# A change to a kernel

A Trainium2 kernel in raw Bass. Each change is traced through the code before it is run; then its result is given, and at the end why.

## The inputs

From the reference program:

~~~python
D_MODEL = 1024
BATCH = 1
SEQ = 512
DEPTH = 1
BLOCK = 128
EPS = 1e-6
MLA_HEADS = 8
MLA_NOPE = 64
MLA_ROPE = 32
MLA_V = 64
MLA_KV_RANK = 256
ROPE_THETA = 10000.0
DIL_PATTERNS = ((128, 1), (512, 4), (2048, 16))
N_DIL_GROUPS = 3
DIL_HEADS = 8
DIL_HEAD_DIM = 64
N_EXPERT_GROUPS = 4
EXPERTS_PER_GROUP = 8
N_EXPERTS = N_EXPERT_GROUPS * EXPERTS_PER_GROUP
TOP_K_EXPERT = 2
D_FF_EXPERT = 256
MLA_Q_COLS = MLA_HEADS * (MLA_NOPE + MLA_ROPE)
DIL_COLS = 3 * N_DIL_GROUPS * DIL_HEADS * DIL_HEAD_DIM
GATE_COLS = 2 * D_MODEL
IN_COLS = MLA_Q_COLS + MLA_KV_RANK + MLA_ROPE + DIL_COLS + GATE_COLS
DEPTH_2 = 2
HEAD_DIM = 64
MOBA_HEADS = 8
SB_HEADS = 8
MOBA_WIDTH = MOBA_HEADS * HEAD_DIM
SB_WIDTH = SB_HEADS * HEAD_DIM
ATTN_IN = 3 * (MOBA_WIDTH + SB_WIDTH)
ATTN_OUT = MOBA_WIDTH + SB_WIDTH
MOBA_BLOCK = 256
MOBA_TOPK = 3
MOBA_Q_CHUNK = 32
SB_Q_BLOCK = 128
ROPE_THETA_2 = 500000.0
ROPE_DIMS = HEAD_DIM // 4
GDN_HEADS = 8
GDN_HEAD_DIM = 128
GDN_CONV = 4
def setup_inputs(seed=0):
    out = dict(first_inputs(seed))
    for name, value in second_inputs(seed + 1).items():
        if name != "x":
            out[name + "_2"] = value
    return out
def setup_inputs(seed=0):
    import zlib
    import numpy as np
    out = dict(_drawn_inputs(seed))
    spreads = {}
    factors = {'norm_attn': 4.388,
     'b_gate': 8.0,
     'norm_ckv': 5.895,
     'q_norm_mla': 8.0,
     'k_norm_mla': 8.0,
     'q_norm_dil': 8.0,
     'k_norm_dil': 5.146,
     'b_router_group': 59.16,
     'b_router_expert': 21.522,
     'norm_mix_g_2': 3.19,
     'norm_ffn_g_2': 13.592,
     'gdn_norm_g_2': 26.694,
     'norm_ffn': 5.57}
    for name, (base, spread) in spreads.items():
        noise = np.random.default_rng([zlib.crc32(name.encode()), seed]).standard_normal(out[name].shape)
        drawn = base * np.exp(spread * noise) if base else spread * noise
        out[name] = jnp.asarray(drawn.astype(out[name].dtype))
    for name, factor in factors.items():
        out[name] = (out[name] * factor).astype(out[name].dtype)
    return out
~~~

## The kernel

This version passes the check below. Parts that the changes do not touch are left out, as marked.

~~~python
from contextlib import ExitStack
import numpy as np
import concourse.bass as bass
from concourse import mybir
F32 = mybir.dt.float32
F32R = mybir.dt.float32r
I32 = mybir.dt.int32
U32 = mybir.dt.uint32
ALU = mybir.AluOpType
ACT = mybir.ActivationFunctionType
AX = mybir.AxisListType
P = 128
S = 512
NT = S // P
D = 1024
KD = D // P
EPS = 1e-6
NEG = -1e30
MLA_H, NOPE, ROPE, MLA_V, KV_RANK = 8, 64, 32, 64, 256
MLA_D = NOPE + ROPE
# ... lines 21 to 44 left out
def constants():
# ... lines 46 to 60 left out
    half, half2 = ROPE // 2, ROPE2 // 2
    f1 = np.float32(10000.0) ** (-np.arange(half, dtype=np.float32) / np.float32(half))
    f2 = np.float32(500000.0) ** (-np.arange(half2, dtype=np.float32) * np.float32(2.0) / np.float32(ROPE2))
    parts = {
# ... lines 65 to 83 left out
        "slot": np.tile(np.arange(P), (P, 1)),
    }
    at, n, out = {}, 0, []
    for name, a in parts.items():
        a = np.asarray(a, np.float32)
        at[name] = (n, a.shape[1])
# ... lines 90 to 93 left out
    out, at = {}, 0
# ... lines 95 to 101 left out
ROWS = offsets([("qmla", MLA_D), ("kmla", MLA_D), ("b_rg", N_GRP), ("b_re", NE), ("a_log", H), ("dt_bias", H)])
class Count:
    def __init__(self, k, engine, name, staged=True):
        self.k, self.engine, self.n, self.base = k, engine, 0, 0
# ... lines 106 to 108 left out
    def one(self):
        self.n += 1
        self.k.recent[self.engine] = (self.sem, self.n)
        return self.sem, 1
    def at(self, i):
        return self.sem, self.base + i
    def last(self):
        return self.sem, self.n
class Chunk:
    def __init__(self, slot, kt, n, src):
        self.slot, self.src, self.kt = slot, src, kt
        self.prev, self.freed = slot.held, []
        self.w = slot.buf[:, 0:kt * n].rearrange("p (k n) -> p k n", k=kt)
        slot.count += 16
        self.ready = (slot.sem, slot.count)
        slot.held = self
# ... lines 125 to 127 left out
        self.held = self
        self.freed = list(marks)
class Weights:
    def __init__(self, slots):
        self.slots = slots
    def plan(self, w, c0, n, kt=KD, k0=0):
        slot = self.slots.pop(0)
# ... lines 135 to 149 left out
class Kernel:
# ... lines 151 to 153 left out
        self.counts, self.recent = [], {}
        self.squared = Count(self, "ACT", "squared")
# ... lines 156 to 168 left out
        self.h_root = Count(self, "ACT", "h_root")
        self.h_inv = Count(self, "DVE", "h_inv")
        self.h_wide = Count(self, "PE", "h_wide")
# ... lines 172 to 212 left out
        self.summed = Count(self, "PE", "summed")
# ... lines 214 to 226 left out
        self.bank = [ctx.enter_context(nc.psum_tensor(f"bank{i}", [P, 512], F32)) for i in range(8)]
# ... lines 228 to 230 left out
        self.scr = [self.sb(f"scratch{i}", [P, 512]) for i in range(13)]
# ... lines 232 to 234 left out
    def semaphore(self, name):
# ... lines 236 to 260 left out
        for engine in (nc.scalar, nc.vector, nc.gpsimd):
# ... lines 262 to 273 left out
    def const(self, name, rows=P):
        a, n = self.at_[name]
        first = self.at_["dist0"][0]
        if a >= first:
            a -= first
            return self.mixed[:, 0, :][0:rows, a:a + n]
        return self.consts[0:rows, a:a + n]
# ... lines 281 to 285 left out
    both = (k.mixed[:, row:row + 4, :].rearrange("p a t -> p (a t)"), k.arena[:, 0:4 * S])
# ... lines 287 to 290 left out
def load_weights_sp(k, chunks):
    sp = k.nc.sync
    for ch in chunks:
        for mark in ch.prev.freed:
            sp.wait_ge(*mark)
        sp.dma_start(ch.w, ch.src).then_inc(ch.slot.sem, 16)
# ... lines 297 to 302 left out
def split_lo_dve(k, u):
# ... lines 304 to 307 left out
    u.chunk.freed = [k.lo.last()]
def split_lo_pool(k, u):
# ... lines 310 to 313 left out
    u.chunk.freed = [k.pool_lo.last()]
# ... lines 315 to 322 left out
def plan_blocks(k, w, c0, n, first=0):
    return [Block(k, first + u, k.weights.plan(w, c0, n, kt=2, k0=2 * u), 2 * u, n) for u in range(KD // 2)]
# ... lines 325 to 331 left out
def block_lo_dve(k, b):
    dve = k.nc.vector
    dve.wait_ge(*b.hi_ready)
    dve.tensor_tensor(b.lo, b.chunk.w, b.hi.bitcast(F32), ALU.subtract).then_inc(*k.block_lo.one())
    b.ready = k.block_lo.last()
    b.chunk.freed = [b.ready]
def block_lo_pool(k, b):
# ... lines 339 to 342 left out
    b.chunk.freed = [b.ready]
# ... lines 344 to 352 left out
    for kk in range(b.kt):
        mm = block_rows_pe(k, b, kk, bank, tokens, b.k0 + kk == KD - 1)
# ... lines 355 to 362 left out
        for kk in range(b.kt):
# ... lines 364 to 383 left out
    for kk in range(KD):
        pe.wait_ge(*k.h_hi.at(kk + 1))
        for x, bank in ((u, banks[0]), (v, banks[1])):
# ... lines 387 to 391 left out
        for x, bank in ((u, banks[0]), (v, banks[1])):
# ... lines 393 to 397 left out
    for kk in range(KD):
# ... lines 399 to 403 left out
    for kk in range(KD):
        pe.matmul(bank[:], u.lo[:, kk, :], act[0][:, kk, :], start=False, stop=False)
    for kk in range(KD):
        pe.wait_ge(*k.scaled.at(kk + 1))
        mm = pe.matmul(bank[:], u.hi[:, kk, :], act[1][:, kk, :], start=False, stop=kk == KD - 1)
    mm.then_inc(*k.product.one())
def split_product_pe(k, u, act, bank, first=True, last=True, rows=None):
    pe = k.nc.tensor
    pe.wait_ge(*low_mark(k, u))
    for kk in range(u.kt):
        if rows and rows(kk):
            pe.wait_ge(*rows(kk))
        pe.matmul(bank[:], u.hi[:, kk, :], act[0][:, kk, :], start=first and kk == 0, stop=False)
        pe.matmul(bank[:], u.hi[:, kk, :], act[1][:, kk, :], start=False, stop=False)
        mm = pe.matmul(bank[:], u.lo[:, kk, :], act[0][:, kk, :], start=False, stop=last and kk == u.kt - 1)
    mm.then_inc(*k.product.one())
FOLDED = 3
def first_norm(k, gain, arrived, blocks):
    act, pe, dve = k.nc.scalar, k.nc.tensor, k.nc.vector
    for kk in range(KD):
# ... lines 424 to 432 left out
    groups = [2 * n for n in range(FOLDED)] + list(range(2 * FOLDED, KD))
    for kk in groups:
        pe.wait_ge(*(k.totalled.at(kk // 2 + 1) if kk < 2 * FOLDED else k.exped.at(kk + 1)))
        for i in range(NT):
            mm = pe.matmul(k.bank[3][:, i:i + 1], k.scr[kk][:, i * P:(i + 1) * P], k.warm[:, 0:1],
                           start=kk == 0 and i == 0, stop=kk == KD - 1, skip_group_check=True)
    mm.then_inc(*k.summed.one())
    pe.wait_ge(k.consts_in, 16)
    norm_root_act(k, k.summed.at(1))
# ... lines 442 to 446 left out
    norm_inverse_dve(k)
    norm_spread_pe(k)
    block_lo_dve(k, blocks[0])
    norm_rows_dve(k, gain, None, k.h)
def tail(row, n):
    return row[:, n * (S // 2):(n + 1) * (S // 2)]
def fold_act(k, j, first=0):
# ... lines 454 to 456 left out
    slot = k.scr[10 if j == 0 else 11 + j % 2]
    if j == KD - 1:
        act.wait_ge(*k.folded.at(j - 2))
        for n in range(2):
            act.wait_ge(*k.tail_added.at(n + 1))
            act.activation(tail(slot, n), tail(k.xT[:, j, :], n), ACT.Square).then_inc(*k.tail_squared.one())
        return
    act.wait_ge(*k.added.at(first + j + 1))
    if j >= 3:
        act.wait_ge(*k.folded.at(j - 2))
    act.activation(slot[:], k.xT[:, j, :], ACT.Square).then_inc(*k.squared.one())
# ... lines 468 to 478 left out
def fold_sums_pe(k, lead=None):
# ... lines 480 to 482 left out
    for i in range(NT):
        pe.matmul(k.bank[5][:, i:i + 1], k.scr[10][:, i * P:(i + 1) * P], k.const("ones")[:, 0:1], start=i == 0,
                  stop=False, skip_group_check=True)
    for i in range(NT):
        if i % 2 == 0:
            pe.wait_ge(*tails[i // 2])
        mm = pe.matmul(k.bank[5][:, i:i + 1], k.scr[11 + (KD - 1) % 2][:, i * P:(i + 1) * P], k.const("ones")[:, 0:1],
                       start=False, stop=True, skip_group_check=True)
    mm.then_inc(*k.h_sum.one())
def fill_pe(k, bank, n):
    for _ in range(n):
        k.nc.tensor.matmul(bank[:, 0:2 * P], k.const("ident"), k.consts[:, 0:2 * P], start=True, stop=True)
def norm_spread_pe(k, fill=3):
    pe = k.nc.tensor
    pe.wait_ge(*k.h_inv.at(1))
    for i in range(NT):
        mm = pe.matmul(k.bank[7][:, i * P:(i + 1) * P], k.roots[:, i:i + 1].to_broadcast([P, P]), k.const("ident"),
                       start=True, stop=True)
    mm.then_inc(*k.h_wide.one())
    fill_pe(k, k.bank[4], fill)
def root_table_act(k):
    k.nc.scalar.activation(k.early[:], k.eps[:], ACT.Sqrt).then_inc(*k.act_step.one())
def norm_root_act(k, ready, sums=None):
    act = k.nc.scalar
    if ready:
        act.wait_ge(*ready)
    sums = sums or k.bank[3]
    act.activation(k.roots[:], sums[:, 0:NT], ACT.Sqrt, bias=k.eps[:, 0:1], scale=1.0 / D).then_inc(*k.h_root.one())
def norm_shift_act(k, shift, split, used=None):
    act = k.nc.scalar
    for kk in range(KD):
        act.wait_ge(*k.h_rows.at(kk + 1))
        if used:
            act.wait_ge(*used[kk])
        if shift is None:
            act.copy(split[0][:, kk, :], k.scr[5 + kk % 4][:]).then_inc(*k.h_hi.one())
        else:
            act.activation(split[0][:, kk, :], k.scr[5 + kk % 4][:], ACT.Identity, bias=shift(kk)
                           ).then_inc(*k.h_hi.one())
# ... lines 522 to 532 stand in the diff
            h = k.scr[5 + kk % 4][:] if split else k.hT[:, kk, :]
            dve.scalar_tensor_tensor(out=h, in0=k.xT[:, kk, :], scalar=gain(kk), in1=inv[:], op0=ALU.mult,
                                     op1=ALU.mult).then_inc(*k.h_rows.one())
        if split and kk > 0:
            j = kk - 1
            dve.wait_ge(*k.h_hi.at(j + 1))
            if shift is None:
                dve.tensor_tensor(split[1][:, j, :], k.scr[5 + j % 4][:], split[0][:, j, :].bitcast(F32), ALU.subtract
                                  ).then_inc(*k.h_lo.one())
                continue
            dve.scalar_tensor_tensor(out=split[1][:, j, :], in0=k.scr[5 + j % 4][:], scalar=shift(j),
                                     in1=split[0][:, j, :].bitcast(F32), op0=ALU.add, op1=ALU.subtract
                                     ).then_inc(*k.h_lo.one())
def norm(k, gain):
    fill_pe(k, k.bank[0], 2)
    norm_root_act(k, None, k.bank[5])
    norm_inverse_dve(k)
# ... lines 550 to 564 stand in the diff
        self.freed = [None] * len(units)
        self.hi, self.lo, self.used = [], [], []
        self.sums = [k.scr[2], k.scr[9]]
    def close(self, k):
        self.squares = k.folded.at(KD - 2), [k.tail_squared.at(n + 1) for n in range(2)]
        self.ended = k.product.last()
        self.added = k.added.last()
def lead_row_act(k, lead, j):
# ... lines 573 to 576 left out
    act.activation(lead.h[0][:, j, :], k.xT[:, j, :], ACT.Identity, scale=lead.gain(j)).then_inc(*k.lead_hi.one())
    lead.hi.append(k.lead_hi.last())
def lead_row_dve(k, lead, j):
# ... lines 580 to 584 left out
    dve.scalar_tensor_tensor(out=lead.h[1][:, j, :], in0=k.xT[:, j, :], scalar=lead.gain(j),
# ... lines 586 to 588 left out
def lead_split_act(k, lead, n):
    act, u = k.nc.scalar, lead.units[n]
    act.wait_ge(*u.chunk.ready)
    act.wait_ge(*(lead.freed[n] or lead.ended))
    act.copy(u.hi[:], u.chunk.w).then_inc(*k.lead_split.one())
    u.high = k.lead_split.last()
def lead_split_dve(k, lead, n):
# ... lines 596 to 599 left out
    u.chunk.freed.append(u.low)
def lead_split_pool(k, lead, n):
# ... lines 602 to 605 left out
    u.chunk.freed.append(u.low)
def lead_bias_pool(k, lead, n):
# ... lines 608 to 617 left out
    for half, dst in ((0, out), (4, other)):
        pool.tensor_tensor(dst, w[:, half:half + 4, :], lead.shift(slice(half, half + 4)).unsqueeze(2).to_broadcast([P, 4, P]),
                           ALU.mult).then_inc(*(step.one() if half == 0 else k.lead_summed.one()))
    lead.units[n].chunk.freed.append(k.lead_summed.last())
# ... lines 622 to 628 left out
    lead.summed = k.lead_summed.last()
def lead_pe(k, lead, banks):
    pe, act = k.nc.tensor, lead.h
    pairs = list(zip(lead.units[0:2], banks))
    pe.wait_ge(*lead.added)
    for kk in range(KD):
        pe.wait_ge(*lead.hi[kk])
        for x, bank in pairs:
# ... lines 637 to 641 left out
        for x, bank in pairs:
# ... lines 643 to 650 left out
        if kk == 2:
            norm_spread_pe(k, 0)
    pe.wait_ge(*lead.summed)
    for n in range(2):
        mm = pe.matmul(k.bank[5][:, 8 + n:9 + n], lead.sums[n][:, 0:P], k.const("ones")[:, 0:1], start=True, stop=True)
    mm.then_inc(*k.lead_turned.one())
def lead_norm(k, lead, banks, between=()):
# ... lines 658 to 661 left out
    norm_inverse_dve(k)
    lead_pe(k, lead, banks)
    norm_root_act(k, k.h_sum.at(1), k.bank[5])
# ... lines 665 to 669 left out
    norm_shift_act(k, lead.shift, lead.h, lead.used)
    k.nc.scalar.copy(k.scr[4][:], k.bank[7][:]).then_inc(*k.lead_wide.one())
    norm_rows_dve(k, lead.gain, lead.shift, lead.h)
# ... lines 673 to 677 left out
    for kk in range(KD):
# ... lines 679 to 682 left out
        mm = pe.matmul(bank[:], u.hi[:, kk, :], act[1][:, kk, :], start=False, stop=kk == KD - 1)
    mm.then_inc(*k.product.one())
def split_norm(k, gain, shift, split, units):
    k.pool_units = 1
    fill_pe(k, k.bank[0], 2)
    norm_root_act(k, None, k.bank[5])
# ... lines 689 to 691 left out
    norm_shift_act(k, shift, split)
    for u in units[2:4]:
        split_hi_act(k, u)
    norm_inverse_dve(k)
    norm_spread_pe(k)
    split_lo_dve(k, units[0])
    norm_rows_dve(k, gain, shift, split)
# ... lines 699 to 706 left out
def head_root_act(k, t, heads, width):
# ... lines 708 to 710 left out
    act.activation(ss, ss, ACT.Sqrt, bias=k.eps[:, 0:1], scale=1.0 / width).then_inc(*k.rooted.one())
# ... lines 712 to 716 left out
def head_scale_dve(k, t, src, heads, width, out, factor=None):
# ... lines 718 to 720 left out
    if factor is None:
        dve.reciprocal(ss, ss).then_inc(*k.inverted.one())
    else:
        dve.reciprocal(ss, ss).then_inc(*k.dve_step.one())
# ... lines 725 to 742 left out
class Job:
    def __init__(self, tile, h, query, keys, scale, values, negmax, den, slope=None, mask=None):
        self.slope, self.mask = slope, mask
        self.tile, self.h, self.query, self.keys, self.scale = tile, h, query, keys, scale
        self.values, self.negmax, self.den = values, negmax, den
# ... lines 748 to 752 left out
def heads_attention_pe(k, jobs):
    pe = k.nc.tensor
    for s in range(len(jobs) + 7):
# ... lines 756 to 771 left out
        if 0 <= t < len(jobs) and t % 2 == 1:
# ... lines 773 to 778 left out
            for b in range(i + 1):
                for odd in range(2):
                    mm = pe.matmul(bank[odd * HD:(odd + 1) * HD, a * P:(a + 1) * P], jobs[t - 1 + odd].values[b],
# ... lines 782 to 794 left out
    at = slice(i * P, (i + 1) * P)
    k.nc.scalar.copy(pair[0][:, 0:4, at], k.mixed[:, 0:4, at]).then_inc(*k.shifted.one())
def split_tile_dve(k, pair, i):
    at = slice(i * P, (i + 1) * P)
# ... lines 799 to 844 left out
def heads_attention_dve(k, jobs, out, pair=None):
    dve = k.nc.vector
    for s in range(len(jobs) + 7):
# ... lines 848 to 860 left out
        if 0 <= t < len(jobs) and jobs[t].h == H - 1:
            i = jobs[t].tile
            dve.wait_ge(*k.exped.at(t + 1))
            dve.reciprocal(k.den[:, i, :], k.den[:, i, :]).then_inc(*k.inverted.one())
# ... lines 865 to 927 left out
def attention_dve(k, jobs, out, other):
    dve = k.nc.vector
    for s in range(len(jobs) + 7):
        if s % 2 == 1:
            next(other, None)
        if s < len(jobs):
# ... lines 934 to 936 left out
            dve.tensor_tensor_reduce(out=k.bank[s % 3][:, 0:j.n], in0=k.bank[s % 3][:, 0:j.n], in1=dist,
                                     scale=-slope, scalar=-NEG, op0=ALU.add, op1=ALU.min, accum_out=j.negmax
# ... lines 939 to 956 left out
        self.layer, self.c, self.acc, self.half = layer, c, acc, None
# ... lines 958 to 960 left out
def modulation_load_pool(k, p):
# ... lines 962 to 964 left out
    pool.dma_start(p.chunk.w, p.chunk.src).then_inc(p.chunk.slot.sem, 16)
# ... lines 966 to 990 left out
        p.chunk.freed = [k.pool_summed.last()]
# ... lines 992 to 999 left out
    for kk in range(KD // 2, KD):
# ... lines 1001 to 1007 left out
    p.half = k.mod_half.last()
# ... lines 1009 to 1015 left out
    for kk in range(1, KD):
# ... lines 1017 to 1020 left out
    p.chunk.freed = [k.mod_summed.last()]
# ... lines 1022 to 1030 left out
        mm = pe.matmul(k.bank[7][:, p.c * n + j:p.c * n + j + 1], acc[:, j * P:(j + 1) * P],
                       k.const("ones")[:, 0:1], start=True, stop=True)
# ... lines 1033 to 1047 left out
    for kk in range(KD):
        nc.sync.dma_start(k.xT[:, kk, :], io["xT"][kk * P:(kk + 1) * P, :]).then_inc(k.x_in[kk], 16)
    nc.sync.dma_start(k.consts[:], io["consts"][:, 0:k.at_["dist0"][0]]).then_inc(k.consts_in, 16)
def setup_late_sp(k):
    nc, io = k.nc, k.io
    first = k.at_["dist0"][0]
# ... lines 1054 to 1066 left out
def setup_dve(k):
    dve = k.nc.vector
    dve.memset(k.eps[:], EPS).then_inc(*k.angled.one())
# ... lines 1070 to 1089 left out
    k.eps, k.kgain, k.early = k.sb("eps", [P, 1]), k.sb("kgain", [P, 1]), k.sb("early", [P, 1])
# ... lines 1091 to 1174 left out
def dilated_project_act(k, g, blocks, queries, kt, v):
    act = k.nc.scalar
    for t in range(48 + 1):
# ... lines 1178 to 1189 left out
        if n is not None and n < 8:
            part, i = n // 4, n % 4
            act.wait_ge(*k.turned.at(n + 1))
            src, gain = k.bank[n][:].rearrange("p (a t) -> p a t", a=4), columns(k.col[("qdil", "kdil")[part]], g)
# ... lines 1194 to 1199 left out
            else:
                act.activation(kt[:, :, i * P:(i + 1) * P], src, ACT.Identity, scale=gain).then_inc(*k.gained.one())
# ... lines 1202 to 1217 left out
def mod_slot(k, buf, i):
    return Slot(buf, k.semaphore(f"mod_weights{i}_in"), k.recent.values())
PIECES = (0, 6, 15, 24)
def dilated(k, plans, after):
# ... lines 1222 to 1236 left out
    for g in range(GROUPS):
        blocks = plans[g]
        first, behind = PIECES[g:g + 2]
# ... lines 1240 to 1288 left out
        mm = pe.transpose(k.bank[3][0:DIL_H, i * P:(i + 1) * P], coef[:, i * DIL_H:(i + 1) * DIL_H], k.const("ident"))
# ... lines 1290 to 1292 left out
        at = (2 * NT + i) * DIL_H
        mm = pe.matmul(k.bank[2][:, at:at + DIL_H], t8[:, 2, i * P:(i + 1) * P], eye, start=True, stop=True)
# ... lines 1295 to 1304 left out
        bank = k.bank[(0, 1, 3, 4)[i]]
# ... lines 1306 to 1323 left out
def combine_dve(k, outs, t8, e, coef):
# ... lines 1325 to 1348 left out
    dve.reciprocal(low, low).then_inc(*k.dve_step.one())
# ... lines 1350 to 1401 left out
    half = ROPE // 2
# ... lines 1403 to 1407 left out
def mla_project_act(k, blocks, q, krope, ckv_t):
    act = k.nc.scalar
    for t in range(48 + 9):
# ... lines 1411 to 1427 left out
        if n is not None and n >= 8:
            i = n - 8
            act.wait_ge(*k.turned.at(n + 1))
            for j in range(2):
                act.activation(ckv_t[:, j, i * P:(i + 1) * P], k.bank[i][:, j * P:(j + 1) * P], ACT.Identity,
                               scale=columns(k.col["norm_ckv"], j)).then_inc(*k.gained.one())
# ... lines 1434 to 1480 left out
    ch.freed = [k.projected.last()]
def mla_keys_act(k, v, kt, krope, bias):
    act = k.nc.scalar
    act.activation(k.scr[12][:, 0:NT * ROPE], krope.rearrange("p a n -> p (a n)"), ACT.Square).then_inc(*k.exped.one())
    for s in range(8 + 4):
# ... lines 1486 to 1491 left out
        if 0 <= t < 8:
# ... lines 1493 to 1496 left out
            act.activation(ss, ss, ACT.Sqrt, bias=bias[:, t % 4:t % 4 + 1], scale=1.0 / MLA_D).then_inc(*k.rooted.one())
        t = s - 4
        if t >= 0:
# ... lines 1500 to 1502 left out
            act.activation(kt[0:MLA_D, t // 4 * 4:t // 4 * 4 + 4, t % 4 * P:(t % 4 + 1) * P],
                           k.bank[4 + t % 2][0:MLA_D, :].rearrange("p (a t) -> p a t", a=4), ACT.Identity,
                           scale=k.kgain[0:MLA_D, :]).then_inc(*k.act_copied.one())
def mla_keys_dve(k, bias):
# ... lines 1507 to 1512 left out
    dve.tensor_reduce(bias, heads_of(k.scr[12][:, 0:NT * ROPE], NT), AX.X, ALU.add).then_inc(*k.dve_step.one())
    dve.wait_ge(*k.dve_step.last())
    dve.tensor_scalar(bias, bias, 1.0 / MLA_D, EPS, ALU.mult, ALU.add).then_inc(*k.merged.one())
# ... lines 1516 to 1527 left out
def mla_keys_pool(k, krope):
    pool = k.nc.gpsimd
    half = ROPE // 2
    turned, tmp = heads_of(k.scr[11][:, 0:NT * ROPE], NT), k.scr[8]
    view = lambda i: heads_of(tmp[:, i * NT * half:(i + 1) * NT * half], NT)
    gain = k.row["kmla"][:, NOPE:].unsqueeze(1).to_broadcast([P, NT, ROPE])
    pool.tensor_tensor(turned, krope, gain, ALU.mult).then_inc(*k.pool_step.one())
# ... lines 1535 to 1557 left out
    for kk in range(KD):
        sp.dma_start(k.xT[:, kk, :], k.io["xT"][kk * P:(kk + 1) * P, :]).then_inc(back, 16)
    return back, 16 * KD
def mla(k, blocks, latent):
# ... lines 1562 to 1574 left out
    bias = k.scr[7][:, 0:NT]
# ... lines 1576 to 1588 left out
    heads_attention_act(k, jobs, first=plan.units[:MERGE_AHEAD])
# ... lines 1590 to 1609 left out
    for kk in range(KD):
# ... lines 1611 to 1613 left out
    for kk in range(KD):
# ... lines 1615 to 1617 left out
def add_residual_dve(k, bank, j, gate, halved=None):
# ... lines 1619 to 1732 left out
class Step:
    def __init__(self, pair, j, slot, units, wait_out):
        self.pair, self.j, self.slot, self.units, self.wait_out = pair, j, slot, units, wait_out
# ... lines 1736 to 1768 left out
def swiglu_act(k, steps, hid, lead, following):
    act = k.nc.scalar
    pairs = 0
    for s in range(len(steps)):
# ... lines 1773 to 1783 left out
        if steps[s].pair:
            st, g = steps[s], k.scr[pairs % 2]
            if lead and pairs == 0:
                act.wait_ge(*k.lead_scaled.at(1))
                act.activation(g[:], g[:], ACT.Silu, bias=k.lead_bias[:, 0:1]).then_inc(*k.rooted.one())
# ... lines 1789 to 1796 left out
            act.copy(hid[0][:, st.slot, :], g[:]).then_inc(*k.gained.one())
# ... lines 1798 to 1871 left out
def swiglu(k, plan, gain, shift, lead=None, following=None):
# ... lines 1873 to 1887 left out
        following.freed = [k.product.at(plan.count - 3), k.product.at(plan.count - 2)] + following.freed[2:]
# ... lines 1889 to 1905 left out
        i, half = n // 2, n % 2
# ... lines 1907 to 1915 left out
        i, half = n // 2, n % 2
# ... lines 1917 to 1919 left out
def router_pe(k, r):
# ... lines 1921 to 1923 left out
    for kk in range(KD):
        pe.wait_ge(*k.h_rows.at(kk + 1))
        mm = pe.matmul(k.bank[3][0:nl, :], k.router[:, kk, :], k.hT[:, kk, :], start=kk == 0, stop=kk == KD - 1)
# ... lines 1927 to 1930 left out
        mm = pe.transpose(k.bank[4][:, i * nl:(i + 1) * nl], k.scr[8][0:nl, i * P:(i + 1) * P],
                          k.const("ident", nl)[:, 0:nl])
# ... lines 1933 to 1938 left out
        mm = pe.matmul(tally[0:NE, 0:1], r.both[:, i, :], k.const("ones")[:, 0:1], start=i == 0, stop=i == NT - 1)
    mm.then_inc(*k.scored.one())
    mm = pe.matmul(rank[:, 0:NT * NE], k.const("before"), r.both.rearrange("p t e -> p (t e)"), start=True, stop=False,
                   skip_group_check=True)
    for j in range(NT - 1):
        later = rank[:, (j + 1) * NE:NT * NE].rearrange("p (t e) -> p t e", e=NE)
        mm = pe.matmul(later, k.const("ones"), r.both[:, j:j + 1, :].to_broadcast([P, NT - 1 - j, NE]), start=False,
                       stop=j == NT - 2, skip_group_check=True)
    mm.then_inc(*k.finished.one())
    pe.wait_ge(*k.reduced.at(1))
    before = k.const("before", NE)[:, 0:NE]
# ... lines 1950 to 1959 left out
        mm = pe.matmul(k.bank[7][:, 0:NPAIR], r.in_slot[:, n, :], r.in_tile[:, n, :], start=n == 0, stop=n == 2 * NT - 1)
    mm.then_inc(*k.weighed.one())
def router_act(k, r, tiles):
    act = k.nc.scalar
    act.activation(k.early[:], k.eps[:], ACT.Exp).then_inc(*k.act_step.one())
# ... lines 1965 to 1971 left out
def router_dve(k, r):
# ... lines 1973 to 1978 left out
    first = ROWS["b_rg"][0]
    bias = k.rows[:, first:first + nl].unsqueeze(1).to_broadcast([P, NT, nl])
# ... lines 1981 to 2029 left out
    dve.reciprocal(stat[:, 3, :], stat[:, 3, :]).then_inc(*step.one())
# ... lines 2031 to 2036 left out
    first, later = tmp[:, 0, :], tmp[:, 1, :]
# ... lines 2038 to 2059 left out
    dve.tensor_tensor(r.place, r.place, first.unsqueeze(1).to_broadcast([P, NT, NE]), ALU.add).then_inc(*step.one())
# ... lines 2061 to 2086 left out
class Routes:
    def __init__(self, L):
# ... lines 2089 to 2096 left out
        self.both = self.take(NT * NE).rearrange("p (t e) -> p t e", t=NT)
# ... lines 2098 to 2101 left out
        self.blocks = self.take(11 + NOVER)
# ... lines 2103 to 2108 left out
        self.xb = [self.take(D) for _ in range(3)]
        self.xbT = [self.take(D) for _ in range(2)]
        self.yb = [self.take(D) for _ in range(3)]
    def take(self, n, dt=None):
        a = self.L[:, self.used:self.used + n]
        self.used += n
        return a if dt is None else a.bitcast(dt)
class Load:
    def __init__(self, slot, w, kt, block):
        self.slot, self.prev, self.freed = slot, slot.held, []
        self.flat = slot.buf[:, 0:2048]
# ... lines 2120 to 2124 left out
        if self.late:
            slot.late_count += 16
            self.sem, self.ready = slot.late_sem, (slot.late_sem, slot.late_count)
        else:
            slot.count += 16
            self.sem, self.ready = slot.sem, (slot.sem, slot.count)
        slot.held = self
# ... lines 2132 to 2141 left out
def plan_load(k, slots, name, kt, block):
    slot = slots.pop(0)
    slots.append(slot)
    return Load(slot, k.io[name], kt, block)
def experts_sp(k, loads):
    sp = k.nc.sync
    for ld in loads:
        for mark in ld.prev.freed:
            sp.wait_ge(*mark)
        sp.dma_start(ld.flat, ld.src).then_inc(ld.sem, 16)
def experts_pool(k, r, order, late):
# ... lines 2153 to 2156 left out
    for s in range(-2, NPAIR + 4):
# ... lines 2158 to 2169 left out
        for ld in late.get(s, ()):
            for mark in ld.prev.freed:
# ... lines 2172 to 2179 left out
def experts_pe(k, r, pairs):
    pe = k.nc.tensor
    fill_pe(k, k.bank[7], 10)
    for s in range(NPAIR + 3):
# ... lines 2184 to 2195 left out
        if 0 <= p < NPAIR:
# ... lines 2197 to 2200 left out
            for bank, loads, done in ((k.bank[2], pairs[p].gate, k.projected), (k.bank[3], pairs[p].up, k.scored)):
# ... lines 2202 to 2209 left out
                for ld in loads:
                    ld.freed = [done.last()]
# ... lines 2212 to 2221 left out
        if 0 <= p < NPAIR:
# ... lines 2223 to 2235 left out
            for ld in pairs[p].down:
                ld.freed = [k.weighed.last()]
# ... lines 2238 to 2281 left out
            dve.wait_ge(*k.product.at(p + 1))
            if p >= 3:
                dve.wait_ge(k.tile_out[p % 3], 16 * (p // 3))
            dve.tensor_copy(r.yb[p % 3][:, 0:512], k.bank[5][:]).then_inc(*k.dve_copied.one())
def collect_pool(k, r, pairs):
    pool = k.nc.gpsimd
    for i in range(NT):
        for n in range(2):
# ... lines 2290 to 2297 stand in the diff
            dve.wait_ge(*k.gained.at(i + 1))
            dve.scalar_tensor_tensor(out=a, in0=a, scalar=r.stat[:, 4, i:i + 1], in1=b, op0=ALU.mult, op1=ALU.add
                                     ).then_inc(*k.merged.one())
        if i >= 1:
            j = i - 1
            for half in range(2):
                x = k.xT[:, 4 * half:4 * half + 4, j * P:(j + 1) * P]
# ... lines 2305 to 2310 stand in the diff
    act = k.nc.scalar
    root_table_act(k)
    for i in range(NT + 1):
        if i < NT:
            b = pairs[i][1]
            act.wait_ge(k.collected[i], 32)
# ... lines 2317 to 2338 stand in the diff
            if i >= 2:
                pe.wait_ge(*k.added.at(2 * (i - 2) + half + 1))
            for q in range(4):
                mm = pe.transpose(collect_bank(k, i, half)[:, q * P:(q + 1) * P],
                                  pairs[i][0][:, (4 * half + q) * P:(4 * half + q + 1) * P], k.const("ident"))
            mm.then_inc(*k.turned.one())
        if i >= 1:
            collect_sums_pe(k, i - 1)
    collect_sums_pe(k, NT - 1)
def open_moe(k):
    k.open_area()
    marks = list(k.recent.values())
# ... lines 2351 to 2353 left out
    for i, slot in enumerate(k.expert_slots):
        slot.late_sem, slot.late_count = k.semaphore(f"late_weights{i}_in"), 0
    k.routes = Routes(k.sb("moe", [P, MOE_WIDTH]))
    a = k.at_["slot"][0]
# ... lines 2358 to 2361 left out
def moe(k):
    r, slots = k.routes, list(k.expert_slots)
# ... lines 2364 to 2367 left out
    k.collected = [k.semaphore(f"collected{i}") for i in range(NT)]
# ... lines 2369 to 2380 left out
        if s >= 2:
            planned += pairs[s - 2].plan_down(k, slots)
        loads += [ld for ld in planned if not ld.late]
        late[s - 1] = [ld for ld in planned if ld.late]
    experts_pe(k, r, pairs)
    experts_act(k, r)
    experts_dve(k, r)
    experts_pool(k, r, order, late)
# ... lines 2389 to 2395 stand in the diff
    collect_dve(k, r, pairs)
    collect_pe(k, pairs)
    collect_act(k, r, pairs)
    k.close_area()
TOKEN_PARTS = (0, 1, 2, 5)
def groups_project_pe(k, blocks, wide):
    pe = k.nc.tensor
    tokens = lambda i: slice(i * P, (i + 1) * P)
    first_blocks_pe(k, blocks[:4], k.bank[0:4], tokens)
    for t in range(16, 64):
# ... lines 2406 to 2410 left out
        if n is not None and n < 8:
# ... lines 2412 to 2418 left out
        for kk in range(KD):
# ... lines 2420 to 2425 left out
def groups_project_act(k, blocks, va, qb, kb, vb):
    act = k.nc.scalar
    for t in range(64 + 32 + 1):
# ... lines 2429 to 2431 left out
        if n is not None:
# ... lines 2433 to 2439 left out
        if t > 64 and t % 4 == 0:
            m = t // 4 - 17
            act.wait_ge(*k.projected.at(16 + m + 1))
            act.activation((qb, kb)[m // 4][:, m % 4, :], k.bank[m][:], ACT.Copy, scale=1.0 if m < 4 else HD ** -0.5
                           ).then_inc(*k.shifted.one())
def groups_project_pool(k):
    half = ROPE2 // 2
# ... lines 2447 to 2450 left out
def groups_project_dve(k, blocks, queries, ka):
    dve = k.nc.vector
    for t in range(88):
        if t % 4 == 1 and t // 4 + 2 < 24:
            block_lo_dve(k, blocks[t // 4 + 2])
        n = ended(t - 10)
        if n is not None and n < 8:
# ... lines 2458 to 2467 left out
def plan_groups(k):
    w_in = k.io["attn_w_in_2"]
    blocks = [b for n, part in enumerate(TOKEN_PARTS) for b in plan_blocks(k, w_in, part * 512, 512, first=4 * n)]
# ... lines 2471 to 2504 left out
        self.both = k.arena[:, 0:2 * S].rearrange("p (a n) -> p a n", a=2)
        self.w = [k.scr[1 + b] for b in range(5)]
        self.bank = [k.bank[b] for b in STICK_BANK]
# ... lines 2508 to 2514 left out
    blocks = t.rearrange("p (c n) -> p c n", c=4)
# ... lines 2516 to 2520 left out
def stick_scores_pe(k, st, p, b):
# ... lines 2522 to 2525 left out
    bank = st.bank[b]
    if b == 2:
        mm = pe.matmul(bank[:].rearrange("p (a n) -> p a n", a=2), keys(2), st.padded[:, 2 * p:2 * p + 2, 2 * P:S],
                       start=True, stop=True)
    elif b > 2:
        mm = pe.matmul(bank[:], keys(0), st.padded[:, 2 * p + b - 3, :], start=True, stop=True)
    else:
        pe.matmul(bank[:, 3 * P:S], keys(3), st.padded[:, 2 * p + b, 3 * P:S], start=True, stop=True)
        mm = pe.matmul(bank[:, 0:3 * P], keys(1), st.padded[:, 2 * p + b, P:S], start=False, stop=True,
                       skip_group_check=True)
    mm.then_inc(*k.scored.one())
def stick_sums_pe(k, st, p, b):
    pe = k.nc.tensor
    bank = st.bank[b]
    ready = {2: "later2", 0: "later1", 1: "later1", 3: "mask3", 4: "mask4"}[b]
    pe.wait_ge(*k.reduced.at(7 * p + SUMS[ready]))
    pe.matmul(bank[:], k.const("neg_from"), st.u[b], start=False, stop=False, skip_group_check=True)
    if b == 2:
        mm = pe.matmul(bank[:].rearrange("p (a n) -> p a n", a=2)[:, :, P:2 * P], k.const("neg_before"),
                       st.both[:, :, 3 * P:S], start=False, stop=True, skip_group_check=True)
    elif b > 2:
        mm = pe.matmul(bank[:, P:S], k.const("neg_ones"), st.both[:, b - 3, 0:3 * P], start=False, stop=True,
                       skip_group_check=True)
    else:
        mm = pe.matmul(bank[:, P:3 * P], k.const("neg_before"), st.u[2][:, b * 2 * P:(b + 1) * 2 * P], start=False,
                       stop=True, skip_group_check=True)
    mm.then_inc(*k.turned.one())
def stick_weigh_pe(k, st, p):
# ... lines 2554 to 2558 left out
    for i in range(NT):
        for a in range(2):
            h = 2 * p + a
            mm = pe.matmul(out[a * HD:(a + 1) * HD, i * P:S], st.vb[:, i, h * HD:(h + 1) * HD], st.weights(a, i),
                           start=i == 0, stop=i == NT - 1, skip_group_check=True)
# ... lines 2564 to 2566 left out
def half_product_pe(k, u, act, first, bank):
    pe = k.nc.tensor
    pe.wait_ge(*half_low(k, u))
    for kk in range(4):
        pe.matmul(bank[:], u.hi[:, kk, :], act[0][:, first + kk, :], start=kk == 0, stop=False)
        pe.matmul(bank[:], u.hi[:, kk, :], act[1][:, first + kk, :], start=False, stop=False)
        mm = pe.matmul(bank[:], u.lo[:, kk, :], act[0][:, first + kk, :], start=False, stop=kk == 3)
# ... lines 2574 to 2605 left out
def stick_pe(k, st, units, pair):
# ... lines 2607 to 2612 left out
    for p in range(H // 2):
        following = list(STICK) if p + 1 < H // 2 else []
# ... lines 2615 to 2626 left out
def stick_act(k, st, units, pair):
# ... lines 2628 to 2642 left out
    for p in range(H // 2 + 1):
# ... lines 2644 to 2648 left out
        if p < H // 2:
            for b in STICK:
                act.wait_ge(*k.exped.at(stick_place(p, b)))
                act.activation(st.u[b], st.u[b], ACT.Ln, bias=1.0).then_inc(*k.rooted.one())
# ... lines 2653 to 2678 left out
            dve.tensor_tensor(diagonal(b, u), diagonal(b, u), over_blocks(b, k.const("before")), ALU.mult
                              ).then_inc(*k.reduced.one())
# ... lines 2681 to 2753 left out
        both = k.sb("gate_pairs", [P, 2, NT, 2 * H])
# ... lines 2755 to 2763 left out
    bank = k.bank[6]
    pe.wait_ge(*k.scaled.at(1))
    for kk in range(KD):
# ... lines 2767 to 2773 left out
        mm = pe.transpose(bank[:, i * 2 * H:(i + 1) * 2 * H], k.scr[9][0:2 * H, i * P:(i + 1) * P],
                          k.const("ident", 2 * H)[:, 0:2 * H])
# ... lines 2776 to 2782 left out
def gates_act(k, gt, ch, before):
# ... lines 2784 to 2795 left out
    act.activation(gt.t, gt.t, ACT.Exp, scale=-1.0).then_inc(*step.one())
# ... lines 2797 to 2833 left out
def channels_pe(k, units, h, hg, other, tiles):
    pe = k.nc.tensor
    for s in range(NCH + 3):
# ... lines 2837 to 2849 left out
        if 0 <= n < NCH:
# ... lines 2851 to 2855 left out
            if n < HG:
                row = hg * HG + n
                pe.matmul(k.bank[7][0:8, :], k.const("strip")[:, 15 - row:23 - row], acc[:], start=n == 0,
                          stop=n == HG - 1).then_inc(*k.summed.one())
            elif n < 2 * HG:
# ... lines 2861 to 2866 left out
                mm.then_inc(*k.summed.one())
# ... lines 2868 to 2923 left out
def channels_dve(k, units, gt, hg, other, state, tiles):
# ... lines 2925 to 2928 left out
    for n in range(NCH):
# ... lines 2930 to 2940 left out
        if n >= 6:
            dve.wait_ge(*k.summed.at(n - 5))
# ... lines 2943 to 2957 left out
def query_rows_dve(k, hg):
    dve = k.nc.vector
    sums, rows = k.bank[7][0:8, :], k.scr[11][0:8, :]
    dve.wait_ge(*k.summed.at(HG))
# ... lines 2962 to 2966 left out
def lengths_act(k, gt):
    act = k.nc.scalar
    act.wait_ge(*k.summed.at(2 * HG))
    act.activation(flat(gt.ln), k.bank[7][:, 0:NT * HG], ACT.Ln, bias=k.eps[:, 0:1]).then_inc(*k.shifted.one())
    act.wait_ge(*k.shifted.at(1))
    act.activation(flat(gt.rk), flat(gt.ln), ACT.Exp, scale=-0.5).then_inc(*k.shifted.one())
# ... lines 2973 to 3007 left out
    def at(self, i, event):
        return self.c.at(i // 2 * len(self.events) + self.events.index(event) + 1)
# ... lines 3010 to 3379 left out
def gated_pe(k, units, h, rows, tiles, pair, following):
    pe = k.nc.tensor
    for n in range(H + 2):
# ... lines 3383 to 3389 left out
        for m in range(4 * n, 4 * n + 4) if n < 2 else ():
            pe.wait_ge(*k.exped.at(m + 1))
            pe.matmul(k.bank[7][0:8, :], k.const("strip")[:, 15 - m:23 - m], k.scr[m % 4][:], start=m == 0,
                      stop=m == H - 1).then_inc(*k.summed.one())
# ... lines 3394 to 3422 left out
def gated_act(k, units, rows, pair, following):
    act = k.nc.scalar
    def square(n):
        if n >= 4:
            act.wait_ge(*k.summed.at(n - 3))
# ... lines 3428 to 3431 left out
    for n in range(H):
        for m in range(4 * n, 4 * n + 4) if n < 2 else ():
            square(m)
        if n == 2:
            act.wait_ge(*k.normed.at(1))
            act.activation(rows[0:8, :], rows[0:8, :], ACT.Sqrt).then_inc(*k.act_step.one())
# ... lines 3438 to 3453 left out
def gated_dve(k, units, rows, pair, gate, following):
    dve = k.nc.vector
    rows_memset_dve(k, rows)
    dve.wait_ge(*k.summed.at(H))
# ... lines 3458 to 3462 left out
    dve.reciprocal(rows[0:8, :], rows[0:8, :]).then_inc(*k.inverted.one())
# ... lines 3464 to 3539 left out
def build(nc, io, at, out):
    with ExitStack() as ctx:
# ... lines 3542 to 3578 left out
        first = Swiglu(k, 0)
# ... lines 3580 to 3631 left out
~~~

## The check

Each version is built for the chip and then run in the instruction-level simulator with its race detector on. The run must end, and the outputs must be finite and agree with the reference within bounds. A version can fail by a data race, a semaphore race, a deadlock, NaN or inf, wrong values, a read of memory that it has not written, or a refusal by the build. The simulator fills memory that was never written with NaN and refuses most reads of bytes that still belong to an earlier tile.

## Change 1, to the kernel above

~~~diff
--- before.py
+++ after.py
@@ -522,11 +522,14 @@
 def norm_inverse_dve(k):
     k.nc.vector.wait_ge(*k.h_root.at(1))
     k.nc.vector.reciprocal(k.roots[:], k.roots[:]).then_inc(*k.h_inv.one())
-def norm_rows_dve(k, gain, shift, split):
-    dve = k.nc.vector
-    inv = k.bank[7]
-    dve.wait_ge(*k.h_wide.at(1))
+def norm_rows_dve(k, gain, shift, split, inv=None, first=None):
+    dve = k.nc.vector
+    if inv is None:
+        inv = k.bank[7]
+        dve.wait_ge(*k.h_wide.at(1))
     for kk in range(KD + 1):
+        if kk == 1 and first:
+            first()
         if kk < KD:
             if split and kk >= 4:
                 dve.wait_ge(*k.h_lo.at(kk - 3))
@@ -550,15 +553,12 @@
     norm_spread_pe(k)
     norm_rows_dve(k, gain, None, None)
 def block_norm(k, gain, shift, blocks):
-    norm_root_act(k, None)
     block_hi_act(k, blocks[0])
     block_hi_act(k, blocks[1])
     block_lo_pool(k, blocks[1])
     norm_shift_act(k, shift, k.h)
-    norm_inverse_dve(k)
-    norm_spread_pe(k)
-    block_lo_dve(k, blocks[0])
-    norm_rows_dve(k, gain, shift, k.h)
+    fill_pe(k, k.bank[4], 3)
+    norm_rows_dve(k, gain, shift, k.h, k.scr[4], lambda: block_lo_dve(k, blocks[0]))
 class Lead:
     def __init__(self, k, gain, shift, h, units, ready):
         self.gain, self.shift, self.h, self.units, self.ready = gain, shift, h, units, ready
@@ -2290,8 +2290,15 @@
             pool.indirect_dma_start(out=pairs[i][n], out_offset=None, in_=k.y_dram,
                                     in_offset=bass.IndirectOffsetOnAxis(ap=r.sloti[:, n * NT + i:n * NT + i + 1],
                                                                         axis=0)).then_inc(k.collected[i], 16)
+def spread_roots(k, i):
+    return k.scr[4][:, i * P:(i + 1) * P]
+def sums_bank(k, i):
+    return k.bank[2 + i % 2 + 4 * (i // 2)]
 def collect_dve(k, r, pairs):
     dve = k.nc.vector
+    def inverse(i):
+        dve.wait_ge(*k.h_root.at(i + 1))
+        dve.reciprocal(spread_roots(k, i), spread_roots(k, i)).then_inc(*k.h_inv.one())
     for i in range(NT + 1):
         if i < NT:
             a, b = pairs[i]
@@ -2305,6 +2312,9 @@
                 dve.wait_ge(*k.turned.at(2 * j + half + 1))
                 dve.tensor_tensor(x, x, collect_bank(k, j, half)[:].rearrange("p (a t) -> p a t", a=4), ALU.add
                                   ).then_inc(*k.added.one())
+        if i >= 2:
+            inverse(i - 2)
+    inverse(NT - 1)
 def collect_bank(k, i, half):
     return k.bank[4 * (i % 2) + half]
 def collect_act(k, r, pairs):
@@ -2317,22 +2327,31 @@
             act.activation(b, b, ACT.Identity, scale=r.stat[:, 5, i:i + 1]).then_inc(*k.gained.one())
         for n in range(2 * (i - 1), 2 * i) if i else ():
             act.wait_ge(*k.added.at(n + 1))
-            if n >= 2:
-                act.wait_ge(*k.summed.at(n - 1))
-            act.activation(k.scr[11 + n % 2][:].rearrange("p (a t) -> p a t", a=4),
+            if n >= 4:
+                act.wait_ge(*k.summed.at(n // 2 - 1))
+            act.activation(k.scr[9 + n % 4][:].rearrange("p (a t) -> p a t", a=4),
                            k.xT[:, 4 * (n % 2):4 * (n % 2) + 4, (i - 1) * P:i * P], ACT.Square
                            ).then_inc(*k.squared.one())
+        if i >= 2:
+            collect_root_act(k, i - 2)
+    collect_root_act(k, NT - 1)
+def collect_root_act(k, i):
+    act = k.nc.scalar
+    act.wait_ge(*k.summed.at(i + 1))
+    act.activation(spread_roots(k, i), sums_bank(k, i)[:, 0:P], ACT.Sqrt, bias=k.eps[:, 0:1], scale=1.0 / D
+                   ).then_inc(*k.h_root.one())
 def collect_sums_pe(k, i):
     pe = k.nc.tensor
     for half in range(2):
         n = 2 * i + half
         pe.wait_ge(*k.squared.at(n + 1))
         for a in range(4):
-            mm = pe.matmul(k.bank[3][:, i:i + 1], k.scr[11 + n % 2][:, a * P:(a + 1) * P], k.const("ones")[:, 0:1],
-                           start=n == 0 and a == 0, stop=half == 1 and a == 3, skip_group_check=True)
-        mm.then_inc(*k.summed.one())
+            mm = pe.matmul(sums_bank(k, i)[:, 0:P], k.const("ones"), k.scr[9 + n % 4][:, a * P:(a + 1) * P],
+                           start=half == 0 and a == 0, stop=half == 1 and a == 3)
+    mm.then_inc(*k.summed.one())
 def collect_pe(k, pairs):
     pe = k.nc.tensor
+    fill_pe(k, k.bank[7], 26)
     for i in range(NT):
         pe.wait_ge(*k.merged.at(i + 1))
         for half in range(2):
@@ -2389,7 +2408,7 @@
     experts_sp(k, loads)
     k.meet()
     for slot in k.weight_slots:
-        slot.freed, slot.held = list(k.recent.values()) + [(k.collected[1], 32)], slot
+        slot.freed, slot.held = list(k.recent.values()) + [(k.collected[NT - 1], 32)], slot
     last = k.expert_slots[-1].buf
     pairs = [(r.xb[0], r.xb[1]), (r.xb[2], r.yb[0]), (r.yb[1], r.yb[2]), (last[:, 0:D], last[:, D:2 * D])]
     collect_pool(k, r, pairs)
~~~

### Trace

1. The hunks in order:
 - `norm_rows_dve` gains `inv` and `first`. With `inv` given, the `h_wide` wait and bank 7 are skipped. `first()` runs at kk == 1.
 - `block_norm` loses root, inverse and spread. It gains `fill_pe(k, k.bank[4], 3)`, reads `scr[4]`, and passes `block_lo_dve` as `first`.
 - `collect_dve` gains `inverse(i)` on 128-column slices of `scr[4]`, with `h_root` and `h_inv`.
 - `collect_act` writes squares to `scr[9 + n % 4]`, with a new `summed` wait, and calls `collect_root_act`.
 - `collect_sums_pe` writes [128, 128] sums to `sums_bank`, with one `summed` per tile. `collect_pe` starts with 26 fills into bank 7.
 - `moe` makes the weight slots wait for `collected[NT - 1]` instead of `collected[1]`.

2. Banks. `2 + i % 2 + 4 * (i // 2)` gives 2, 3, 6, 7 for i = 0..3. `collect_bank` gives `4 * (i % 2) + half`, that is 0, 1, 4, 5. Can ACT read a sums bank while PE writes it? Each sums bank belongs to one tile, and ACT waits for `k.summed.at(i + 1)`, attached to the eighth matmul of that tile. While ACT reads bank 2, PE may be in 3, 4, 5 or 6, so no bank is shared. The fills touch bank 7 columns 0..255 before tile 3's `start=True` matmul on the same engine; matmuls complete in program order by the Trainium skill's TensorE page. Closed.

3. Sum arithmetic. A square slot is viewed `"p (a t)"` with a = 4 row groups and t = 128 tokens. `pe.matmul(sums_bank(k, i)[:, 0:P], k.const("ones"), k.scr[9 + n % 4][:, a * P:(a + 1) * P]` computes ones.T @ squares: every output partition holds the column sums per token. Two halves times four groups cover 1024 features. `start=half == 0 and a == 0` fires once and `stop` once, at half 1, a 3. The eight matmuls are consecutive, in one bank. `k.const("ones")` is already a full 128-wide stationary operand in `router_pe`, where it feeds `rank` on all partitions. ACT then gives sqrt(sum / D + eps) and DVE the reciprocal. Slice i of `scr[4]` lines up with the tokens `(i - 1) * P:i * P` of `xT` whose squares were taken one trip later. Values agree with the old root-then-spread form.

4. Square slots. n = 0..3 use 9, 10, 11, 12 without a wait. n = 4 and n = 5 reuse 9 and 10, last read by tile 0; the wait is `summed.at(1)`. n = 6 and n = 7 reuse 11 and 12, read by tile 1; the wait is `summed.at(2)`. With `mm.then_inc` now outside the half loop, `summed` counts tiles, so both values are right. The counter's other old reader, `k.summed.at(n - 1)`, is gone.

5. Does the longer handshake deadlock?
 - i = 0, 1: ACT scales tiles 0 and 1, then squares 0, 1 after added 1, 2. DVE reaches those after turned 1, 2. PE transposes tile 1, then makes summed 1 from squared 1, 2.
 - i = 2: ACT scales tile 2 first, so DVE merges 3 and adds 3, 4; turned 3, 4 came before summed 1. ACT squares 2, 3, waits for summed 1 and emits root 1. DVE's `inverse(0)` follows its own added 3, 4, so it blocks nothing ACT needs.
 - i = 3: ACT emits gained 4, and DVE merges 4. PE, after merged 3 and added 1, 2, has emitted turned 5, 6 before `collect_sums_pe(1)`. Added 5, 6 release squares 4, 5. Summed 2 needs squared 3, 4 only. Root 2 and inverse 1 follow.
 - i = 4: turned 7, 8 need merged 4 and added 3, 4. DVE adds 7, 8; ACT squares 6, 7 after summed 2; PE makes summed 3, then 4. Roots 3 and 4, inverses 2 and 3 drain.
 No cycle exists.

6. Are the counts relative to this part? `at` returns `self.base + i`. The old collect code used `gained.at`, `merged.at`, `added.at` and `summed.at` from 1 after `k.meet()`, although those counters served earlier work. `h_root` and `h_inv` are built with the same default `staged=True`. The base update itself is left out. The earlier `norm` consumes `h_root.at(1)` too, so the same rebase must hold for that counter; the printed constructors give it the same kind.

7. `scr[4]` hazards. ACT writes slice i, and DVE waits for `k.h_root.at(i + 1)` before the in-place reciprocal. The slices are disjoint. The norm's row scratch is `5 + kk % 4`, slots 5..8, and the squares use 9..12, so nothing printed overwrites 4. The next reader is row 0 of `norm_rows_dve`, on DVE, with no wait printed. The Trainium skill warns that DVE order alone does not protect a same-engine read after write. Does anything lie between? `k.close_area()` does. The old `norm_root_act(k, None)` read bank 3 straight after it, while the old `collect_act` had waited only for `summed.at(6)` of 8. That passing read needed an order on PE's last work supplied outside `collect_act`, and `recent` holds each engine's last mark, now `h_inv` for DVE. Whether an engine also waits on its own mark is in left-out lines.

8. The new PE starts. `fill_pe(k, k.bank[7], 26)` follows `k.meet()`, and `fill_pe(k, k.bank[4], 3)` follows `close_area`. DVE's last read of bank 4 is added 7 (tile 3, half 0). Must PE know of it? PE's last printed waits are squared 7 and 8, and ACT issued those squares after `k.added.at(7)` and `k.added.at(8)`. So bank 4 is already free through that chain, whatever the meeting does. For bank 7 before collect, the meeting is the only printed order, and its body is left out; the operands `ident` and `consts` are read-only.

9. `block_norm` order. ACT: hi of blocks 0 and 1, then the shifts waiting for `h_rows`. DVE: row 0, then `block_lo_dve` waiting for block 0's `hi_ready`, then row 1, then the low part of row 0 waiting for h_hi 1. ACT's first two copies need only weights. `hi_ready` is set before the lambda runs, since `block_hi_act(k, blocks[0])` is called earlier. No cycle. `scalar_tensor_tensor` now has `xT` and `scr[4]`, both full-height SBUF operands starting in quadrant 0: legal, without the different-quadrant hang condition.

10. Removed waits. `h_wide` guarded bank 7, which is no longer read here. `norm_shift_act` still waits for each `h_rows`. PE's product waits on `h_hi` and on the blocks are unchanged. Banks 2 and 3, last read by ACT's roots, are rewritten only after `h_hi`, produced by ACT later. Closed apart from ACT completion order: DVE's inverses waited on every `h_root` before the rows that `h_hi` depends on.

11. Weight slots. Each gather adds 16, two per tile, so `(k.collected[NT - 1], 32)` is the final value. Pool issues those gathers without depending on the new weights. The wait only starts loads later.

12. Weighing. Arithmetic, banks, slot reuse and handshakes close on printed lines. The riskiest access is the unguarded DVE read of `scr[4]` after `close_area`. It rests on the boundary meeting, supported but not fully shown by the old unwaited read of bank 3. The bank 7 fills after `k.meet()` rest likewise on it. No fault is established, so a pass is forecast.

Verdict before the run: it passes the check (chance of passing: 82 in 100).

### Result

The version passed the check. It also gave the right result on a Trainium2 chip.

## Why change 1 passed

A near version failed with a data race:

~~~text
PsumBankConflict: PSUM bank conflict (core 0): PE WRITE(bank3) and the earlier Activation READ(bank3) both use PSUM bank 3, partitions 0-31, and nothing orders them: the earlier instruction is Activation instruction #645 and engine PE is only synchronized with Activation instructions through #643.
Prior Instruction I-10358 : ACT Activation wait:S[summed]>=2 out=[dt.float32@sb_scratch4_set:[[512, 128], [1, 128]]] in=[dt.float32@bank3_set:[[512, 128], [1, 128]], dt.float32@sb_eps_set:[[1, 128], [1, 1]], 0.0009765625, 0] func=ActivationFunctionType.Sqrt  update:S[h_root]++1
[cut]
~~~

From that version to this one:

~~~diff
--- before.py
+++ after.py
@@ -2293,4 +2293,6 @@
 def spread_roots(k, i):
     return k.scr[4][:, i * P:(i + 1) * P]
+def sums_bank(k, i):
+    return k.bank[2 + i % 2 + 4 * (i // 2)]
 def collect_dve(k, r, pairs):
     dve = k.nc.vector
@@ -2337,5 +2339,5 @@
     act = k.nc.scalar
     act.wait_ge(*k.summed.at(i + 1))
-    act.activation(spread_roots(k, i), k.bank[3][:, i * P:(i + 1) * P], ACT.Sqrt, bias=k.eps[:, 0:1], scale=1.0 / D
+    act.activation(spread_roots(k, i), sums_bank(k, i)[:, 0:P], ACT.Sqrt, bias=k.eps[:, 0:1], scale=1.0 / D
                    ).then_inc(*k.h_root.one())
 def collect_sums_pe(k, i):
@@ -2345,6 +2347,6 @@
         pe.wait_ge(*k.squared.at(n + 1))
         for a in range(4):
-            mm = pe.matmul(k.bank[3][:, i * P:(i + 1) * P], k.const("ones"), k.scr[9 + n % 4][:, a * P:(a + 1) * P],
-                           start=n == 0 and a == 0, stop=half == 1 and a == 3, skip_group_check=True)
+            mm = pe.matmul(sums_bank(k, i)[:, 0:P], k.const("ones"), k.scr[9 + n % 4][:, a * P:(a + 1) * P],
+                           start=half == 0 and a == 0, stop=half == 1 and a == 3)
     mm.then_inc(*k.summed.one())
 def collect_pe(k, pairs):
~~~

The place most easily broken is the overlap between PE summing one tile and ACT taking the root of the previous one. `collect_sums_pe` waits only for `squared`, never for `h_root`. In `collect_act` the squares of a tile come before the previous tile's root, so the squares let PE go on while that root is still ahead of ACT.

The near version put all four tiles in `k.bank[3][:, i * P:(i + 1) * P]`. Its message names an Activation with `wait:S[summed]>=2`, scale 0.0009765625 and input bank3: that is `collect_root_act(k, 0)`. It is #645, and PE was synchronized only through #643. The PE write is likely tile 1's sums, released by that tile's squares. Disjoint columns do not help. The PSUM page gives the rule and the message applies it: two engines in one bank and quadrant need an order.

`return k.bank[2 + i % 2 + 4 * (i // 2)]` gives banks 2, 3, 6 and 7, one per tile, while `collect_bank` uses 0, 1, 4 and 5. ACT's root waits for its own tile's last matmul, and no later write in `collect_pe` returns to that bank. The 26 fills of bank 7 precede tile 3's sums on PE. With one tile per bank, `start=half == 0 and a == 0` also opens each group properly.

The trace in hindsight. Step 2 decided it: one sums bank per tile, and a root that waits for its own tile's `summed`.

Its list is false: "While ACT reads bank 2, PE may be in 3, 4, 5 or 6". After summed 1, PE can be in 0 and 1 (tile 2's transposes) and 3 (tile 1's sums). Banks 4 and 5 need merged 4, hence gained 4, and bank 6 needs squared 5; ACT gives both after root 0.

Steps 6, 7 and 8 rested on left-out code for the counter bases, `close_area` and `meet`; step 9 on the unseen `block_hi_act`, and step 10 on unseen rewrites of banks 2 and 3, leaving out 6 and 7, which the roots also read last. The simulator raised none of these doubts, and the separate chip run gave the right result.

To carry over. When one engine's per-tile PSUM results are read by another engine while the next tile is being produced, check that each tile has its own bank (or at least its own quadrant) or that the writer is ordered after the reader; disjoint columns of one bank and quadrant are not enough.
